# A change to a kernel

A Trainium2 kernel in raw Bass. Each change is traced through the code before it is run; then its result is given, and at the end why.

## The inputs

From the reference program:

~~~python
D_MODEL = 1024
BATCH = 1
SEQ = 256
DEPTH = 2
DEC_BATCH = 8
DEC_SEQ = 4
PAST_LEN = 2048
PAGE_SIZE = 128
N_AB_LAYERS = (DEPTH + 1) // 2
N_C_LAYERS = DEPTH // 2
H_A = 8
N_A = 64
C_A = H_A * N_A
W_LORA = 64
A_LORA = 64
G_LORA = 128
A_SHIFT_COLS = 3 * C_A + W_LORA + A_LORA + G_LORA
RWKV_GN_EPS = 64e-5
H_B = 4
DK_B = 128
DV_B = 128
C_B = H_B * DV_B
RET_CHUNK = 128
ROPE_THETA = 10000.0
RET_GN_EPS = 1e-5
AB_COLS = A_SHIFT_COLS + 2 * H_B * DK_B + 2 * C_B
H_C = 8
DK_C = 128
DV_C = 128
C_C = H_C * DV_C
CONV_W = 4
GDN_CHUNK = 64
N_QKV_C = 2 * H_C * DK_C + C_C
C_COLS = N_QKV_C + 2 * H_C + C_C
D_FF = 2816
LN_EPS = 1e-5
DEEPNORM_ALPHA = (2 * DEPTH) ** 0.25
DEEPNORM_BETA = (8 * DEPTH) ** -0.25
kernel_name = 'rwkv7_retnet_gdn_macaron_deepnorm_step'
~~~

The reference program's inputs, by name, type and shape:

~~~text
x_prompt: float32 [1, 256, 1024]
x_sample: float32 [8, 4, 1024]
state_rwkv_shift: float32 [1, 8, 1792]
state_rwkv: float32 [1, 8, 8, 64, 64]
state_ret: float32 [1, 8, 4, 128, 128]
state_gdn_conv: float32 [1, 8, 3, 3072]
state_gdn: float32 [1, 8, 8, 128, 128]
ln_g: float32 [2, 3, 1024]
ln_b: float32 [2, 3, 1024]
ffn_w_gate: float32 [2, 2, 1024, 2816]
ffn_w_up: float32 [2, 2, 1024, 2816]
ffn_w_down: float32 [2, 2, 2816, 1024]
ab_w_in: float32 [1, 1024, 3840]
ab_w_out: float32 [1, 1024, 1024]
rwkv_mu: float32 [1, 1792]
rwkv_w0: float32 [1, 512]
rwkv_w2: float32 [1, 64, 512]
rwkv_a0: float32 [1, 512]
rwkv_a2: float32 [1, 64, 512]
rwkv_g2: float32 [1, 128, 512]
rwkv_k_k: float32 [1, 512]
rwkv_k_a: float32 [1, 512]
rwkv_r_k: float32 [1, 8, 64]
rwkv_gn_g: float32 [1, 512]
rwkv_gn_b: float32 [1, 512]
ret_gn_g: float32 [1, 512]
ret_gn_b: float32 [1, 512]
gdn_w_in: float32 [1, 1024, 4112]
gdn_conv_w: float32 [1, 4, 3072]
gdn_A_log: float32 [1, 8]
gdn_dt_bias: float32 [1, 8]
gdn_norm_g: float32 [1, 128]
gdn_w_out: float32 [1, 1024, 1024]
~~~

## The kernel

This version passes the check below. Parts that the changes do not touch are left out, as marked.

~~~python
from contextlib import ExitStack
import numpy as np
import concourse.bass as bass
from concourse import mybir
F32 = mybir.dt.float32
F32R = mybir.dt.float32r
ALU = mybir.AluOpType
ACT = mybir.ActivationFunctionType
P = 128
D = 1024
DT = D // P
SEQ, DB, DS = 256, 8, 4
NS = DB * DS
T = SEQ + NS
F = 2816
FT = F // P
ALPHA = 4.0 ** 0.25
# ... lines 18 to 21 left out
LEVELS = 6
# ... lines 23 to 31 left out
RAW, SPL = 4, 2
# ... lines 33 to 42 left out
WARM = 16
ZA_ORDER = [12, 13, 4, 5, 6, 7, 0, 1, 2, 3, 8, 9, 10, 11]
ZPW = 1 + SEQ + DB * 5
def layout_constants():
# ... lines 47 to 67 left out
    first = np.zeros(T, bool)
    first[0:SEQ:CH] = True
    first[SEQ::DS] = True
    allc["scan"] = np.tile(np.where(first, 0.0, 1.0)[None], (P, 1))
# ... lines 72 to 98 left out
    for group in (allc, ab, gd):
        at, parts = 0, []
        for k, v in group.items():
# ... lines 102 to 109 left out
PCOLS = {}
_at = 0
for _n, _w in (("ln_g", 48), ("ln_b", 48), ("mu", ZA), ("w0", 4), ("a0", 4), ("kk", 4), ("ka", 4), ("rk", 4),
               ("gng", 4), ("gnb", 4), ("rgg", 4), ("rgb", 4), ("conv", 4 * QKV), ("ng", 1), ("alog", 1),
               ("dtb", 1)):
# ... lines 115 to 120 stand in the diff
    jobs = []
    def norm(n):
        jobs.extend([("mean", n), ("var", n)])
    def invert(tag):
        for l in range(1, LEVELS):
# ... lines 126 to 189 left out
def bank_of(key):
    return JOBS[key] % JOB_BANKS
def uses_before(key):
    return JOBS[key] // JOB_BANKS
def stage_table():
    table, unit, uses = {}, 0, [0, 0, 0, 0]
    for name, kind, n in STAGES:
        table[name] = (kind, n, unit, list(uses))
        for k in range(n):
            if kind != "down" or k % 2 == 0:
# ... lines 200 to 202 left out
TABLE, UNITS, _ = stage_table()
FIRST_UNIT = {}
for _name, (_kind, _n, _u, _) in TABLE.items():
# ... lines 206 to 209 left out
for _name, _kind, _n in STAGES:
    if _kind == "down":
# ... lines 212 to 214 left out
        W1_ROW[_name] = _a
        _a += _n
N_W1, N_W2 = _a, _b
PHASES = ["ffn0", "norm0", "ab0", "norm1", "ffn1", "norm2", "ffn2", "norm3", "gdn0", "norm4", "ffn3", "norm5"]
PHASE_STAGES = {ph: ([f"up{ph[3]}", f"down{ph[3]}"] if ph[:3] == "ffn" else []) for ph in PHASES}
# ... lines 220 to 225 stand in the diff
M_COLS = 25728
A_Z, A_KT, A_BATCH = 0, 0, 1152
A_A, A_CUM, A_EIN, A_EE = 4736, 5888, 7040, 8192
A_LD, A_KK, A_TB, A_GATE = 9344, 10496, 11648, 12800
A_NAT, A_XK, A_GT, A_H, A_S, A_PC, A_LC, A_SH = 13952, 18560, 21632, 22656, 23680, 24704, 24752, 24880
# ... lines 231 to 236 left out
def delta_kernel(nc, a):
    ctx = ExitStack()
    with ctx:
        def sb(name, cols, dt=F32):
            return ctx.enter_context(nc.sbuf_tensor(name, [P] + list(cols), dt))
        _sems = {}
        def sem(name):
            if name not in _sems:
                _sems[name] = ctx.enter_context(nc.semaphore(name))
            return _sems[name]
        raw = [sb(f"raw{i}", [UW2]) for i in range(RAW)]
        whi = [sb(f"whi{i}", [UW2], F32R) for i in range(SPL)]
# ... lines 249 to 257 stand in the diff
        cst = sb("cst", [CONST_ALL.shape[1]])
        mixc = sb("mixc", [3240])
        par = sb("par", [NPAR])
# ... lines 261 to 268 stand in the diff
        gemm = [ctx.enter_context(nc.psum_tensor(f"gemm{i}", [P, 512], F32)) for i in range(4)]
        jobb = [ctx.enter_context(nc.psum_tensor(f"job{i}", [P, 512], F32)) for i in range(JOB_BANKS)]
        raw_in = [sem(f"raw_in{i}") for i in range(RAW)]
        hi_ready, lo_ready = sem("hi_ready"), sem("lo_ready")
        unit_done = sem("unit_done")
        bank_free = [sem(f"bank_free{i}") for i in range(4)]
        filled = [sem(f"filled{i}") for i in range(JOB_BANKS)]
        drained = [sem(f"drained{i}") for i in range(JOB_BANKS)]
        x_hi, x_lo = sem("x_hi"), [sem("x_lo_even"), sem("x_lo_odd")]
        hid_hi, hid_lo = sem("hid_hi"), sem("hid_lo")
        def C(name, rows=slice(0, P)):
            at, w = CAT[name]
            src = mixc if name in MIX_NAMES else cst
            return src[rows, at:at + w]
        def pc(name, i=0, rows=slice(0, P)):
            at, _ = PCOLS[name]
            return par[rows, at + i:at + i + 1]
        def m(at, *dims, rows=slice(0, P)):
            n = int(np.prod(dims))
            ap = M[rows, at:at + n]
            names = "abcd"[:len(dims)]
            if len(dims) == 1:
                return ap
            return ap.rearrange("p (" + " ".join(names) + ") -> p " + " ".join(names),
                                **dict(zip(names, dims)))
        def full(key):
            return filled[bank_of(key)], uses_before(key) + 1
        def empty(key):
            return drained[bank_of(key)], uses_before(key)
        def out(key):
            return drained[bank_of(key)], uses_before(key) + 1
        def stage_read(eng, stage):
            kind, n, u0, use = TABLE[stage]
            for b in range(4):
                mine = sum(1 for k in range(n) if k % 4 == b and (kind != "down" or k % 2 == 0))
                if mine:
                    eng.wait_ge(bank_free[b], use[b] + mine)
        def wait_count(eng, s, count):
            if not isinstance(count, int) or count > 0:
                eng.wait_ge(s, count)
        def low_parts(eng, ops, version, first, src):
            for d in range(first, DT, 2):
                eng.wait_ge(x_hi, DT * version + d + 1)
                ops.tensor_tensor(xlo[:, d, :], src(d), xhi[:, d, :].bitcast(F32), ALU.subtract
                                  ).then_inc(x_lo[first], 1)
        def bc(ap, dim, n):
            v = ap.unsqueeze(dim)
            shape = list(v.shape)
            shape[dim] = n
            return v.to_broadcast(shape)
        def units(eng, n, body, peel=False, loop=True):
            loops = max((n - 2) // 4, 0) if loop else 0
            first = 1 if peel and loops else 0
            for j in range(4 * first):
                body(0, j)
            if loops > first:
                with eng.Fori(first, loops) as i:
                    for j in range(4):
                        body(i, j)
            for k in range(4 * loops, n):
                body(k // 4, k % 4)
# ... lines 330 to 376 left out
        def ab_tensor(pe, env):
            start, stage = env["start"], env["stage"]
            def fin(ins, key):
                ins.then_inc(filled[bank_of(key)], 1)
# ... lines 381 to 385 left out
            def behind(k):
# ... lines 387 to 608 left out
            def behind_zb(k):
# ... lines 610 to 612 left out
                elif 2 <= k <= 9:
                    t = k - 2
                    pe.wait_ge(bank_free[t % 4], zb_use[t % 4] + t // 4 + 1)
# ... lines 616 to 626 left out
                elif k == 13:
                    pe.wait_ge(bank_free[3], zb_use[3] + 3)
                    for b in range(3):
                        pe.wait_ge(bank_free[b], zb_use[b] + 3)
# ... lines 631 to 691 left out
        def invert_tensor(pe, start, fin, tag, tm, tt, ym, am):
            for l in range(1, LEVELS):
                last = l == LEVELS - 1
# ... lines 695 to 720 left out
        def ab_scalar(act, env):
# ... lines 722 to 724 left out
            def copy(key, dst, src, scale=1.0):
                nc.scalar.activation(dst, src, ACT.Copy, scale=scale).then_inc(drained[bank_of(key)], 1)
            def rows_in(i, j, u0, use):
# ... lines 728 to 731 left out
                act.wait_ge(unit_done, u0 + k + 1)
                nc.scalar.activation(a_zp[:, t, 1:1 + SEQ], gemm[j][:, 0:SEQ], ACT.Copy)
                nc.scalar.activation(a_zp[:, t, 1 + SEQ:ZPW].rearrange("p (b s) -> p b s", s=5)[:, :, 1:5],
                                     gemm[j][:, SEQ:T].rearrange("p (b s) -> p b s", s=DS), ACT.Copy
                                     ).then_inc(bank_free[j], 1)
# ... lines 737 to 740 left out
                elif k in (4, 5, 6):
                    name, dst, bias = (("lora_w", a_ld, "w0"), ("lora_a", a_a, "a0"), ("gate", a_gate, None))[k - 4]
                    for t in range(4):
                        act.wait_ge(*full((name, t)))
                        src = jb((name, t), T)
                        if bias:
                            nc.scalar.activation(dst[:, t, :], src, ACT.Sigmoid, bias=pc(bias, t)
                                                 ).then_inc(drained[bank_of((name, t))], 1)
# ... lines 749 to 753 left out
                elif k == 10:
                    nc.scalar.activation(m(A_TB, 1152), m(A_TB, 1152), ACT.Exp, scale=-0.5).then_inc(sem("knorm"), 1)
# ... lines 756 to 762 left out
            nc.scalar.activation(m(A_CUM, 1152), m(A_CUM, 1152), ACT.Exp, scale=-1.0).then_inc(sem("ecum"), 1)
# ... lines 764 to 807 left out
            def between_zb(i, j, u0, use):
                k = 4 * i + j
                if k >= 12:
                    act.wait_ge(unit_done, u0 + k + 1)
                    nc.scalar.activation(b_z[:, k, :], gemm[j][:, 0:T], ACT.Silu).then_inc(bank_free[j], 1)
                if k == 1:
                    for t in range(4):
                        key = ("gnv", t)
                        act.wait_ge(*full(key))
                        nc.scalar.activation(a_rs[:, t, :], jb(key, T), ACT.Ln, bias=C("eps")[:, 2:3], scale=1.0 / 64
                                             ).then_inc(drained[bank_of(key)], 1)
                elif k == 2:
                    act.wait_ge(*out(("gnv", 3)))
                    nc.scalar.activation(a_rs, a_rs, ACT.Exp, scale=-0.5).then_inc(sem("gn_rstd"), 1)
# ... lines 822 to 845 left out
            def ret_ln(h):
                key = ("rgv", h)
                act.wait_ge(*full(key))
                nc.scalar.activation(b_rt[:, h, :], jb(key, T), ACT.Ln, bias=C("eps")[:, 3:4], scale=1.0 / P
                                     ).then_inc(drained[bank_of(key)], 1)
# ... lines 851 to 854 left out
            nc.scalar.activation(r[:, 0:1152], r[:, 0:1152], ACT.Exp, scale=-0.5).then_inc(sem("rg_rstd"), 1)
            act.wait_ge(sem("y_rwkv"), 1)
            for d in range(DT):
# ... lines 858 to 860 left out
                nc.scalar.activation(xhi[:, d, :], src, ACT.Copy).then_inc(x_hi, 1)
            env["stage"]("abo", env["idle"])
        def invert_scalar(act, tag, ym):
            for l in range(1, LEVELS):
                for j in range(2):
                    for c in range(2):
                        key = ("Y", tag, j, c, l)
                        act.wait_ge(*full(key))
                        nc.scalar.activation(ym[j][half(c)], jobb[bank_of(key)][half(c)].rearrange(
                            "p (h t) -> p h t", h=8), ACT.Copy).then_inc(drained[bank_of(key)], 1)
# ... lines 871 to 1143 left out
        def invert_vector(dve, tag, tm, tt):
            for l in range(1, LEVELS):
                last = l == LEVELS - 1
# ... lines 1147 to 1293 left out
        def gdn_tensor(pe, env):
            start, stage = env["start"], env["stage"]
# ... lines 1296 to 1511 left out
        def gdn_scalar(act, env):
# ... lines 1513 to 1515 left out
            def done(ins, key):
                ins.then_inc(drained[bank_of(key)], 1)
            def copy(key, dst, src, scale=1.0):
                done(nc.scalar.activation(dst, src, ACT.Copy, scale=scale), key)
            def beta(i, j, u0, use):
                act.wait_ge(unit_done, u0 + 1)
                act.wait_ge(sem("const_gd_in"), 16)
                nc.scalar.activation(rows_b, gemm[0][0:HC, 0:T], ACT.Sigmoid)
                nc.scalar.activation(rows_g, gemm[0][R32, 0:T], ACT.Identity, bias=pc("dtb", 0, R32)
                                     ).then_inc(bank_free[0], 1)
            def conv_out(k, slot):
                act.wait_ge(sem("conv"), k * 4 + 4)
                nc.scalar.activation(g_c[:, k, 0:SEQ], g_acc[:, slot, 0:SEQ], ACT.Silu)
                nc.scalar.activation(g_c[:, k, SEQ:T].rearrange("p (b s) -> p b s", s=DS), acc_sample(slot),
                                     ACT.Silu).then_inc(sem("conv_out"), 1)
            def conv_in(k0, behind):
                def consume(i, j, u0, use):
                    k = i * 4 + (k0 + j)
                    act.wait_ge(unit_done, i * 4 + (u0 + j + 1))
                    nc.scalar.activation(g_raw[:, k, 3:3 + SEQ], gemm[j][:, 0:SEQ], ACT.Copy)
                    nc.scalar.activation(g_raw[:, k, 3 + SEQ:PADW].rearrange("p (b s) -> p b s", s=7)[:, :, 3:7],
                                         gemm[j][:, SEQ:T].rearrange("p (b s) -> p b s", s=DS), ACT.Copy
                                         ).then_inc(bank_free[j], 1)
# ... lines 1539 to 1554 left out
            def gate(i, j, u0, use):
                k = 4 * i + j
                act.wait_ge(unit_done, u0 + k + 1)
                nc.scalar.activation(g_zg[:, k, :], gemm[j][:, 0:T], ACT.Copy).then_inc(bank_free[j], 1)
# ... lines 1559 to 1561 left out
                elif k in (2, 3):
                    act.wait_ge(sem("qk_ln"), k - 1)
                    nc.scalar.activation(g_l2[k - 2], g_l2[k - 2], ACT.Exp, scale=-0.5).then_inc(sem("qk_root"), 1)
                elif k == 4:
                    act.wait_ge(sem("g_diff"), 2)
                    for dif in (*g_ym, q_e):
                        nc.scalar.activation(dif, dif, ACT.Exp, scale=-1.0).then_inc(sem("g_dexp"), 1)
# ... lines 1569 to 1582 left out
            def logs(n):
# ... lines 1584 to 1586 left out
                done(nc.scalar.activation(dst, jb(key, w).rearrange("p (h t) -> p h t", h=HC), ACT.Ln,
                                          bias=C("eps")[:, 4:5], scale=1.0 / P), key)
# ... lines 1589 to 1593 left out
            nc.scalar.activation(rows_e, rows_e, ACT.Ln, bias=C("eps", R32)[:, 5:6]).then_inc(sem("soft"), 1)
# ... lines 1595 to 1604 left out
            nc.scalar.activation(g_zg, g_zg, ACT.Silu).then_inc(sem("gated"), 1)
# ... lines 1606 to 1610 left out
            for l in range(1, LEVELS):
# ... lines 1612 to 1620 left out
                elif l == 3:
                    key = ("dsvk", 0)
                    act.wait_ge(*full(key))
                    for n, (dst, col) in enumerate(((q_xv, 0), (q_kd, 2))):
                        for g in range(2):
                            at = (2 * n + g) * P
                            ins = nc.scalar.activation(dst[:, g, :], jb(key)[:, at:at + P], ACT.Copy,
                                                       scale=q_tok[:, col, g:g + 1])
# ... lines 1629 to 1667 left out
            nc.scalar.activation(g_rms, g_rms, ACT.Exp, scale=-0.5).then_inc(sem("rms"), 1)
            act.wait_ge(sem("gdn_s_stored0"), 64)
            for d in range(DT):
                act.wait_ge(sem("y_gdn"), d // 4 + 1)
                nc.scalar.activation(xhi[:, d, :], g_c[:, 16 + d, :], ACT.Copy).then_inc(x_hi, 1)
# ... lines 1673 to 1676 left out
        def gdn_vector(dve, env):
# ... lines 1678 to 1681 left out
            def read(ins, key):
                ins.then_inc(drained[bank_of(key)], 1)
            def none(i, j, u0, use):
                pass
            def conv(k0, behind):
                def consume(i, j, u0, use):
                    k = i * 4 + (k0 + j)
                    dve.wait_ge(bank_free[j], i + (use[j] + 1))
# ... lines 1690 to 1722 left out
            for lo, hi, n in ((0, SEQ, CH), (SEQ, T, DS)):
                a_ = rows_g[:, lo:hi].rearrange("p (c s) -> p c s", s=n)
                o_ = rows_e[:, lo:hi].rearrange("p (c s) -> p c s", s=n)
                V.tensor_tensor(o_, a_[:, :, n - 1:n].to_broadcast([HC, (hi - lo) // n, n]), a_,
                                ALU.subtract).then_inc(sem("rows"), 1)
            dve.wait_ge(sem("rows"), 2)
            for n, src in enumerate((rows_b, rows_g, rows_e)):
                rows = slice(0, HC) if n == 0 else R32
                own = C("sel8", rows).rearrange("p (h c) -> p h c", h=HC)[:, :, 0:NS]
                V.tensor_tensor(q_rows[n], bc(src[:, J2], 1, HC), own, ALU.mult).then_inc(sem("rows4"), 1)
# ... lines 1733 to 1747 left out
            def between(i, j, u0, use):
                k = 4 * i + j
                if k == 1:
# ... lines 1751 to 1757 left out
                    for g in range(2):
                        V.tensor_scalar(q_a[:, g, :].rearrange("p (h t) -> p h t", h=4), g_gb[:, hs(g), J2],
                                        q_tok[:, 1, g:g + 1], None, ALU.subtract).then_inc(sem("g_sub"), 1)
# ... lines 1761 to 1815 left out
            def by_sequence(g):
# ... lines 1817 to 1820 left out
                V.tensor_tensor(q_um, bc(q_u[:, g, :], 1, DB), bc(C("seqs"), 2, P), ALU.mult).then_inc(sem("q_um"), 1)
# ... lines 1822 to 1828 left out
            def gate(n):
# ... lines 1830 to 1832 left out
                dve.wait_ge(sem("gated"), 1)
# ... lines 1834 to 1838 left out
            for l in range(1, LEVELS):
# ... lines 1840 to 1853 left out
                for j in range(2):
# ... lines 1855 to 1859 left out
                    else:
                        V.tensor_tensor(g_tm4[:, 2 * j:2 * j + 2], g_tm4[:, 2 * j:2 * j + 2],
                                        bc(g_tok[:, 0, 2 * j:2 * j + 2, :], 3, CH), ALU.mult).then_inc(sem("g_tb"), 1)
# ... lines 1863 to 1908 left out
        def gdn_pool(pool, env):
# ... lines 1910 to 1929 left out
            for j in range(2):
                pool.wait_ge(sem("g_dexp"), j + 1)
                G.tensor_tensor(g_lt4[:, 2 * j:2 * j + 2], m(G_BATCH + 3072, 4, 4, CH)[:, 2 * j:2 * j + 2],
                                bc(g_tok[:, 0, 2 * j:2 * j + 2, :], 3, CH), ALU.mult).then_inc(sem("g_weighed"), 1)
# ... lines 1934 to 1936 left out
            G.tensor_tensor(q_aq, q_e, bc(C("up4b"), 1, 2), ALU.mult).then_inc(sem("q_up"), 1)
# ... lines 1938 to 1966 left out
            for h in range(4):
                G.tensor_tensor(g_s0[h], g_s0[h], bc(g_egc[:, h, 4:12], 2, P), ALU.mult).then_inc(sem("s0_scaled"), 1)
# ... lines 1969 to 1972 left out
            for ck in range(1, 4):
                for e in range(2):
                    pool.wait_ge(*out(("dKV", ck - 1, e)))
                    pool.wait_ge(*full(("dO", ck - 1, e)))
                    G.tensor_tensor(g_s[ck % 2][:, e], g_s[(ck + 1) % 2][:, e], bc(g_egc[:, e::2, ck], 2, P), ALU.mult
# ... lines 1978 to 1982 left out
            for h in range(4, 8):
                G.tensor_tensor(g_s0[h], g_s0[h], bc(g_egc[:, h, 4:12], 2, P), ALU.mult).then_inc(sem("s0_scaled"), 1)
# ... lines 1985 to 1994 left out
        block = ctx.enter_context(nc.Block())
        phases = PHASES
        @block.sync
        def _(sp):
            for st in [s for ph in phases for s in PHASE_STAGES[ph]]:
                kind, n, u0, _ = TABLE[st]
                src, row, w = (a["w2"], W2_ROW[st], UW2) if kind == "down" else (a["w1"], W1_ROW[st], UW1)
                def load(i, j, u0=u0, src=src, row=row, w=w):
                    sp.wait_ge(lo_ready, i * 4 + (u0 + j - RAW + 1))
                    slot = (u0 + j) % RAW
                    sp.dma_start(raw[slot][:, 0:w], src[i * 4 + (row + j)]).then_inc(raw_in[slot], 16)
                if u0 == 0:
                    for j in range(4):
                        sp.dma_start(raw[j][:, 0:w], src[row + j]).then_inc(raw_in[j], 16)
                    with sp.Fori(1, n // 4) as i:
                        for j in range(4):
                            sp.wait_ge(lo_ready, i * 4 + (j - RAW + 1))
                            sp.dma_start(raw[j][:, 0:w], src[i * 4 + (row + j)]).then_inc(raw_in[j], 16)
                else:
# ... lines 2014 to 2020 stand in the diff
            return UW2 if FIRST_UNIT[unit][1] == "down" else UW1
        def last_unit():
            st = [s for ph in phases for s in PHASE_STAGES[ph]][-1]
            return TABLE[st][2] + TABLE[st][1]
        def next_width(u0, kind, i, j):
            if not isinstance(i, int):
                return UW2 if kind == "down" else UW1
            u = u0 + 4 * i + j + 2
            return width(u) if u < last_unit() else 0
        def left_to_norm(name, i, j):
            return name in NORM_STAGE.values() and isinstance(i, int) and 4 * i + j == TABLE[name][1] - 1
        def second_unit(n):
            u = TABLE[NORM_STAGE[n]][2] + TABLE[NORM_STAGE[n]][1] + 1
            return u if u < last_unit() else None
        def split_hi(act, i, c, w):
            act.wait_ge(raw_in[c % RAW], (i + (c // 4 + 1)) * 16)
            if c >= SPL:
                act.wait_ge(unit_done, i * 4 + (c - SPL + 1))
            nc.scalar.activation(whi[c % SPL][:, 0:w], raw[c % RAW][:, 0:w], ACT.Copy).then_inc(hi_ready, 1)
        def split_lo(dve, i, c, w):
            dve.wait_ge(hi_ready, i * 4 + (c + 1))
            nc.vector.tensor_tensor(wlo[c % SPL][:, 0:w], raw[c % RAW][:, 0:w],
                                    whi[c % SPL][:, 0:w].bitcast(F32), ALU.subtract).then_inc(lo_ready, 1)
        @block.tensor
        def _(pe):
            at = [0]
            def start(key):
                assert JOBS[key] == at[0], (key, at[0])
# ... lines 2049 to 2056 stand in the diff
                    if kind == "down":
                        bank, parts, f0 = gemm[j - j % 2], 11, 11 * (j % 2)
# ... lines 2059 to 2066 stand in the diff
                        wait_count(pe, bank_free[j], i + use[j])
                    for q in range(parts):
                        w = slice(q * P, (q + 1) * P)
                        first = q == 0 and f0 == 0
# ... lines 2071 to 2092 stand in the diff
                bank = start(("mean", n))
                pe.wait_ge(sem("summed"), n + 1)
                pe.matmul(bank[:, 0:T], C("mean"), xsum[:], start=True, stop=False)
# ... lines 2096 to 2101 stand in the diff
                    mm = pe.matmul(bank[:, 0:T], C("mean"), x[:, d, :], start=(d == 0), stop=(d == DT - 1))
                mm.then_inc(filled[bank_of(("var", n))], 1)
                keep_warm(n)
            env = dict(start=start, stage=stage)
# ... lines 2106 to 2112 stand in the diff
                elif kind == "ab":
                    ab_tensor(pe, env)
                elif kind == "gdn":
                    gdn_tensor(pe, env)
        @block.scalar
        def _(act):
            chain = [0]
            def link(ins):
                chain[0] += 1
                ins.then_inc(sem("act_chain"), 1)
                act.wait_ge(sem("act_chain"), chain[0])
            def stage(name, consume):
                kind, n, u0, use = TABLE[name]
                def body(i, j):
                    w = next_width(u0, kind, i, j)
                    if kind not in SPLIT_FIRST:
                        consume(i, j, u0, use)
                    if w and not left_to_norm(name, i, j):
                        split_hi(act, i, u0 + j + 2, w)
                    if kind in SPLIT_FIRST:
                        consume(i, j, u0, use)
                units(act, n, body, peel=u0 == 0 or kind in SPLIT_FIRST, loop=kind not in WRITTEN_OUT)
            def silu(i, j, u0, use):
                if j % 2 == 0:
# ... lines 2137 to 2143 stand in the diff
                nc.scalar.activation(act_scratch[:, 0:1], act_scratch[:, 1:2], func)
            def norm(n):
# ... lines 2146 to 2165 stand in the diff
                    else:
                        nc.scalar.activation(x[:, d, :], r3[:, d, :], ACT.Identity, bias=b).then_inc(sem("x_new"), 1)
                if f"norm{n}" != phases[-1]:
                    for d in range(DT):
                        nc.scalar.activation(x[:, d, :], r3[:, d, :], ACT.Identity, bias=pc("ln_b", n * DT + d)
                                             ).then_inc(sem("x_new"), 1)
            for q in range(2):
                act.dma_start(x[:, 4 * q:4 * q + 4, :], a["x"][:, 4 * q:4 * q + 4, :]).then_inc(sem(f"x_in{q}"), 16)
            for q in range(2):
                split_hi(act, 0, q, UW1)
                act.wait_ge(sem(f"x_in{q}"), 16)
                for d in range(4 * q, 4 * q + 4):
                    nc.scalar.activation(xhi[:, d, :], x[:, d, :], ACT.Copy).then_inc(x_hi, 1)
            act.wait_ge(sem("scratch_set"), 1)
            env = dict(link=link, stage=stage, idle=idle)
            for ph in phases:
# ... lines 2182 to 2188 stand in the diff
                elif kind == "ab":
                    ab_scalar(act, env)
                elif kind == "gdn":
                    gdn_scalar(act, env)
        @block.vector
        def _(dve):
            chain = [0]
            def link(ins):
                chain[0] += 1
                ins.then_inc(sem("dve_chain"), 1)
                dve.wait_ge(sem("dve_chain"), chain[0])
            def stage(name, consume):
                kind, n, u0, use = TABLE[name]
                def body(i, j):
                    w = next_width(u0, kind, i, j)
                    if kind not in SPLIT_FIRST:
                        consume(i, j, u0, use)
                    if w and not left_to_norm(name, i, j):
                        split_lo(dve, i, u0 + j + 2, w)
                    if kind in SPLIT_FIRST:
                        consume(i, j, u0, use)
                units(dve, n, body, peel=u0 == 0 or kind in SPLIT_FIRST, loop=kind not in WRITTEN_OUT)
            def gated(ffn):
                def consume(i, j, u0, use):
                    if j % 2 == 1:
                        h = j // 2
# ... lines 2215 to 2229 stand in the diff
                    nc.vector.scalar_tensor_tensor(out=r3[:, d, :], in0=x[:, d, :], scalar=scale,
# ... lines 2231 to 2240 stand in the diff
                                                  ALU.subtract)
                    if d < DT - 1:
# ... lines 2243 to 2255 stand in the diff
                        dve.wait_ge(x_hi, DT * X_VERSION[n] + d + 1)
                        nc.vector.scalar_tensor_tensor(out=xlo[:, d, :], in0=r3[:, d, :],
                                                       scalar=pc("ln_b", n * DT + d),
                                                       in1=xhi[:, d, :].bitcast(F32), op0=ALU.add,
                                                       op1=ALU.subtract).then_inc(x_lo[d % 2], 1)
            for q in range(2):
                split_lo(dve, 0, q, UW1)
                dve.wait_ge(sem(f"x_in{q}"), 16)
                for d in (4 * q, 4 * q + 2):
                    dve.wait_ge(x_hi, d + 1)
                    nc.vector.tensor_tensor(xlo[:, d, :], x[:, d, :], xhi[:, d, :].bitcast(F32), ALU.subtract
                                            ).then_inc(x_lo[0], 1)
            env = dict(link=link, stage=stage, residual=residual)
# ... lines 2269 to 2276 stand in the diff
                    ab_vector(dve, env)
                elif kind == "gdn":
                    gdn_vector(dve, env)
# ... lines 2280 to 2285 stand in the diff
                ins.then_inc(sem("pool_chain"), 1)
                pool.wait_ge(sem("pool_chain"), chain[0])
            def sum_tiles(n):
                kind, _, _, use = TABLE[NORM_STAGE[n]]
                for d in range(DT - 1):
                    bank = 2 * (d % 2) if kind == "down" else d % 4
                    pool.wait_ge(bank_free[bank], use[bank] + (d // 2 if kind == "down" else d // 4) + 1)
                    if d == 0:
                        continue
                    ins = nc.gpsimd.tensor_tensor(xsum[:], r3[:, 0, :] if d == 1 else xsum[:], r3[:, d, :], ALU.add)
                    if d < DT - 2:
                        link(ins)
                ins.then_inc(sem("summed"), 1)
            def split_hidden(ffn):
# ... lines 2300 to 2306 stand in the diff
                                            ALU.subtract).then_inc(hid_lo, 1)
# ... lines 2308 to 2313 stand in the diff
            pool.dma_start(mixc[:, 0:CONST_AB.shape[1]], a["const_ab"]).then_inc(sem("const_in"), 16)
            pool.dma_start(par[:], a["par"]).then_inc(sem("const_in"), 16)
            pool.dma_start(g2w2, a["lora"]).then_inc(sem("const_in"), 16)
            for ph in phases:
# ... lines 2318 to 2323 stand in the diff
                        pool.wait_ge(sem("stored"), 80)
                    if n == 1 and "gdn0" in phases:
                        pool.dma_start(mixc[:, 0:CONST_GD.shape[1]], a["const_gd"]).then_inc(sem("const_gd_in"), 16)
                elif kind == "ab":
                    ab_pool(pool, env)
# ... lines 2329 to 2341 left out
def lay_out(i):
# ... lines 2343 to 2346 left out
    for name, kind, n in STAGES:
        if kind == "up":
# ... lines 2349 to 2351 left out
        elif kind == "down":
# ... lines 2353 to 2375 left out
    par = np.zeros((P, NPAR), f)
# ... lines 2377 to 2379 left out
    put("ln_g", _tiles(i["ln_g"].reshape(-1)))
    put("ln_b", _tiles(i["ln_b"].reshape(-1)))
# ... lines 2382 to 2426 left out
~~~

## The check

Each version is built for the chip and then run in the instruction-level simulator with its race detector on. The run must end, and the outputs must be finite and agree with the reference within bounds. A version can fail by a data race, a semaphore race, a deadlock, NaN or inf, wrong values, a read of memory that it has not written, or a refusal by the build. The simulator fills memory that was never written with NaN and refuses most reads of bytes that still belong to an earlier tile.

## Change 1, to the kernel above

~~~diff
--- before.py
+++ after.py
@@ -115,6 +115,7 @@
     PCOLS[_n] = (_at, _w)
     _at += _w
 NPAR = _at
+LN_B = PCOLS["ln_b"][0]
 JOB_BANKS = 4
 NAT_ORDER = (0, 3, 1, 2)
 def plan_jobs():
@@ -220,6 +221,8 @@
 PHASE_STAGES["ab0"] = ["za", "zb", "abo"]
 PHASE_STAGES["gdn0"] = ["ba", "qk", "v", "zg", "gdo"]
 NORM_STAGE = {0: "down0", 1: "abo", 2: "down1", 3: "down2", 4: "gdo", 5: "down3"}
+LATE_SCALE = {1: 1, 2: 2, 4: 3}
+TX = T + 2
 X_VERSION = {0: 1, 1: 3, 2: 4, 3: 5, 4: 7}
 FFN_VERSION = {0: 0, 1: 3, 2: 4, 3: 7}
 MIX_NAMES = {"blk", "id64", "rot", "cos", "sin", "rdec", "rdec4", "zeta", "zeta4", "xi", "xi4", "sel8"}
@@ -249,9 +252,11 @@
         wlo = [sb(f"wlo{i}", [UW2], F32R) for i in range(SPL)]
         x = sb("x", [DT, T])
         with ExitStack() as region:
-            xhi = region.enter_context(nc.sbuf_tensor("xhi", [P, DT, T], F32R))
-            xlo = region.enter_context(nc.sbuf_tensor("xlo", [P, DT, T], F32R))
-        s0_space = sb("s0_space", [2 * DT * T])
+            xhi_all = region.enter_context(nc.sbuf_tensor("xhi", [P, DT, TX], F32R))
+            xlo_all = region.enter_context(nc.sbuf_tensor("xlo", [P, DT, TX], F32R))
+        xhi, xlo = xhi_all[:, :, 0:T], xlo_all[:, :, 0:T]
+        s0_space = sb("s0_space", [2 * DT * TX])
+        rstd = sb("rstd", [TX])
         xsum = sb("xsum", [T])
         act_scratch = sb("act_scratch", [2])
         r = sb("r", [DT * T])
@@ -261,8 +266,9 @@
         with ExitStack() as region:
             hhi = region.enter_context(nc.sbuf_tensor("hhi", [P, FT, T], F32R))
             hlo = region.enter_context(nc.sbuf_tensor("hlo", [P, FT, T], F32R))
-            sg = region.enter_context(nc.sbuf_tensor("sg", [P, 2, T], F32))
+            sg = region.enter_context(nc.sbuf_tensor("sg", [P, 2, TX], F32))
             hb = region.enter_context(nc.sbuf_tensor("hb", [P, 2, T], F32))
+            ub = region.enter_context(nc.sbuf_tensor("ub", [P, 2, TX], F32))
         M = ctx.enter_context(nc.sbuf_tensor("M", [P, M_COLS], F32))
         r3 = r[:].rearrange("p (d t) -> p d t", d=DT)
         kr = r[:].rearrange("p (t x s) -> p t x s", t=4, x=2)
@@ -2014,7 +2020,7 @@
                     units(sp, n, load)
             n = int(phases[-1][-1])
             for q in range(2):
-                sp.wait_ge(sem("x_new"), DT * n + 4 * q + 4)
+                sp.wait_ge(sem("x_new"), DT * (n - len(LATE_SCALE)) + 4 * q + 4)
                 sp.dma_start(a["y"][:, 4 * q:4 * q + 4, :], x[:, 4 * q:4 * q + 4, :]).then_inc(sem("y_stored"), 16)
             sp.wait_ge(sem("y_stored"), 32)
         def width(unit):
@@ -2049,8 +2055,12 @@
                 at[0] += 1
                 wait_count(pe, *empty(key))
                 return jobb[bank_of(key)]
-            def stage(name, version, behind=None):
+            def stage(name, version, behind=None, late=None):
                 kind, n, u0, use = TABLE[name]
+                w_ = T if late is None else TX
+                if late is not None:
+                    var_bank = start(("var", late))
+                    k_ = sorted(LATE_SCALE).index(late) + 1
                 def body(i, j):
                     pe.wait_ge(lo_ready, i * 4 + (u0 + j + 1))
                     s = (u0 + j) % SPL
@@ -2059,8 +2069,11 @@
                         hi, lo = hhi, hlo
                     else:
                         bank, parts, f0 = gemm[j], 8, 0
-                        hi, lo = xhi, xlo
+                        hi, lo = xhi_all, xlo_all
                     first_unit = isinstance(i, int) and i == 0 and j == 0
+                    if first_unit and late is not None:
+                        pe.wait_ge(sem("bias_hi"), k_)
+                        pe.wait_ge(sem("bias_lo"), k_)
                     if kind == "down" and isinstance(i, int) and i == 0 and j < 2:
                         pe.wait_ge(hid_lo, FT * version + 11 * (j + 1))
                     if kind != "down" or j % 2 == 0:
@@ -2071,22 +2084,27 @@
                         last = q == parts - 1 and (kind != "down" or j % 2 == 1)
                         if first_unit and kind != "down":
                             pe.wait_ge(x_hi, DT * version + q + 1)
-                        pe.matmul(bank[:, 0:T], whi[s][:, w], hi[:, f0 + q, :], start=first, stop=False)
-                        pe.matmul(bank[:, 0:T], wlo[s][:, w], hi[:, f0 + q, :], start=False, stop=False)
+                        pe.matmul(bank[:, 0:w_], whi[s][:, w], hi[:, f0 + q, 0:w_], start=first, stop=False)
+                        pe.matmul(bank[:, 0:w_], wlo[s][:, w], hi[:, f0 + q, 0:w_], start=False, stop=False)
                         if first_unit and kind != "down":
                             pe.wait_ge(x_lo[q % 2], DT // 2 * version + q // 2 + 1)
-                        mm = pe.matmul(bank[:, 0:T], whi[s][:, w], lo[:, f0 + q, :], start=False, stop=last)
+                        mm = pe.matmul(bank[:, 0:w_], whi[s][:, w], lo[:, f0 + q, 0:w_], start=False, stop=last)
+                        if first_unit and late is not None:
+                            pe.wait_ge(sem("squared"), DT * late + q + 1)
+                            sq = pe.matmul(var_bank[:, 0:T], C("mean"), x[:, q, :], start=q == 0, stop=q == DT - 1)
+                            if q == DT - 1:
+                                sq.then_inc(filled[bank_of(("var", late))], 1)
                     mm.then_inc(unit_done, 1)
                     if behind:
                         behind(4 * i + j)
                 units(pe, n, body, peel=True, loop=kind not in WRITTEN_OUT)
-            def keep_warm(n):
+            def keep_warm(n, count=WARM):
                 if f"norm{n}" == phases[-1]:
                     return
                 names = [name for name, _, _ in STAGES]
                 bank_use = TABLE[names[names.index(NORM_STAGE[n]) + 1]][3][0]
                 wait_count(pe, bank_free[0], bank_use)
-                for _ in range(WARM):
+                for _ in range(count):
                     pe.matmul(gemm[0][:, 0:T], C("mean"), xsum[:], start=True, stop=True)
             def norm(n):
                 pe.wait_ge(sem("const_in"), 64)
@@ -2096,6 +2114,9 @@
                 stage_read(pe, NORM_STAGE[n])
                 pe.matmul(bank[:, 0:T], C("mean"), r3[:, DT - 1, :], start=False, stop=True
                           ).then_inc(filled[bank_of(("mean", n))], 1)
+                if n in LATE_SCALE:
+                    keep_warm(n, 4)
+                    return
                 bank = start(("var", n))
                 for d in range(DT):
                     pe.wait_ge(sem("squared"), DT * n + d + 1)
@@ -2106,7 +2127,7 @@
             for ph in phases:
                 kind, n = ph[:-1], int(ph[-1])
                 if kind == "ffn":
-                    stage(f"up{n}", FFN_VERSION[n])
+                    stage(f"up{n}", FFN_VERSION[n], late={v: k for k, v in LATE_SCALE.items()}.get(n))
                     stage(f"down{n}", n)
                 elif kind == "norm":
                     norm(n)
@@ -2137,7 +2158,16 @@
                     act.wait_ge(unit_done, i * 4 + (u0 + j + 1))
                     if j == 0 or j == 2:
                         wait_count(act, bank_free[j + 1], i + use[j + 1])
-                    nc.scalar.activation(sg[:, j // 2, :], gemm[j][:, 0:T], ACT.Silu).then_inc(bank_free[j], 1)
+                    nc.scalar.activation(sg[:, j // 2, 0:T], gemm[j][:, 0:T], ACT.Silu).then_inc(bank_free[j], 1)
+            def late_stage(name, k):
+                kind, n, u0, use = TABLE[name]
+                def body(i, j):
+                    split_hi(act, i, u0 + j + 2, next_width(u0, kind, i, j))
+                    if j % 2 == 0:
+                        act.wait_ge(bank_free[j], i + (use[j] + 1))
+                        o = sg[:, j // 2, 0:T]
+                        nc.scalar.activation(o, o, ACT.Silu, bias=sg[:, j // 2, T:T + 1]).then_inc(sem("gate_on"), 1)
+                units(act, n, body, peel=True)
             def idle(i, j, u0, use):
                 pass
             def preload(func):
@@ -2146,20 +2176,30 @@
                 if n == 0:
                     act.wait_ge(sem("const_in"), 64)
                 preload(ACT.Sqrt)
+                late = n in LATE_SCALE
+                if late:
+                    split_hi(act, 0, second_unit(n), width(second_unit(n)))
+                    nc.scalar.activation(xhi_all[:, :, T:TX], bc(par[:, LN_B + DT * n:LN_B + DT * n + DT], 2, 2), ACT.Copy
+                                         ).then_inc(sem("bias_hi"), 1)
                 for d in range(DT):
                     if d < DT - 1:
                         act.wait_ge(sem("centred"), (DT - 1) * n + d + 1)
                     else:
                         act.wait_ge(*out(("mean", n)))
+                    if late:
+                        nc.scalar.activation(xhi[:, d, :], r3[:, d, :], ACT.Copy, scale=pc("ln_g", n * DT + d)
+                                             ).then_inc(x_hi, 1)
                     nc.scalar.activation(x[:, d, :], r3[:, d, :], ACT.Square).then_inc(sem("squared"), 1)
-                if second_unit(n):
+                if second_unit(n) and not late:
                     split_hi(act, 0, second_unit(n), width(second_unit(n)))
                 act.wait_ge(*full(("var", n)))
                 eps = C("eps")[:, (0 if n in (1, 4) else 1):][:, 0:1]
-                nc.scalar.activation(m(0, T), jobb[bank_of(("var", n))][:, 0:T], ACT.Sqrt,
+                nc.scalar.activation(rstd[:, 0:T], jobb[bank_of(("var", n))][:, 0:T], ACT.Sqrt,
                                      bias=eps).then_inc(drained[bank_of(("var", n))], 1)
+                if late:
+                    return
                 for d in range(DT):
-                    act.wait_ge(sem("scaled"), DT * n + d + 1)
+                    act.wait_ge(sem("scaled"), DT * (n - sum(k < n for k in LATE_SCALE)) + d + 1)
                     b = pc("ln_b", n * DT + d)
                     if f"norm{n}" != phases[-1]:
                         nc.scalar.activation(xhi[:, d, :], r3[:, d, :], ACT.Identity, bias=b).then_inc(x_hi, 1)
@@ -2182,7 +2222,10 @@
                 kind, n = ph[:-1], int(ph[-1])
                 if kind == "ffn":
                     preload(ACT.Silu)
-                    stage(f"up{n}", silu)
+                    if n == 0:
+                        stage("up0", silu)
+                    else:
+                        late_stage(f"up{n}", n - 1)
                     stage(f"down{n}", idle)
                 elif kind == "norm":
                     norm(n)
@@ -2215,15 +2258,36 @@
                         dve.wait_ge(unit_done, i * 4 + (u0 + j + 1))
                         dve.wait_ge(bank_free[j - 1], i + (use[j - 1] + 1))
                         wait_count(dve, hid_lo, i * 2 + FT * ffn)
-                        nc.vector.tensor_tensor(hb[:, h, :], sg[:, h, :], gemm[j][:, 0:T],
+                        nc.vector.tensor_tensor(hb[:, h, :], sg[:, h, 0:T], gemm[j][:, 0:T],
                                                 ALU.mult).then_inc(bank_free[j], 1)
                 return consume
-            def residual(scale, kind):
+            def late_stage(name, k):
+                kind, n, u0, use = TABLE[name]
+                V = nc.vector
+                def body(i, j):
+                    h = j // 2
+                    dve.wait_ge(unit_done, i * 4 + (u0 + j + 1))
+                    if j % 2 == 0:
+                        wait_count(dve, sem("hidden"), i * 2 + (FT * k + h - 1))
+                        V.tensor_tensor(sg[:, h, :], gemm[j][:, 0:TX], rstd[:], ALU.mult).then_inc(bank_free[j], 1)
+                    else:
+                        V.tensor_tensor(ub[:, h, :], gemm[j][:, 0:TX], rstd[:], ALU.mult).then_inc(bank_free[j], 1)
+                    split_lo(dve, i, u0 + j + 2, next_width(u0, kind, i, j))
+                    if j % 2 == 1:
+                        dve.wait_ge(bank_free[j], i + (use[j] + 1))
+                        dve.wait_ge(sem("gate_on"), i * 2 + (FT * k + h + 1))
+                        wait_count(dve, hid_lo, i * 2 + (FT * (k + 1) + h - 1))
+                        V.scalar_tensor_tensor(out=hb[:, h, :], in0=ub[:, h, 0:T], scalar=ub[:, h, T:T + 1],
+                                               in1=sg[:, h, 0:T], op0=ALU.add, op1=ALU.mult).then_inc(sem("hidden"), 1)
+                units(dve, n, body, peel=True)
+            def residual(scale, kind, late=None):
                 def consume(i, j, u0, use):
                     if kind == "down":
                         if j % 2 == 0:
                             return
                         bank, d = j - 1, i * 2 + j // 2
+                        if late is not None:
+                            dve.wait_ge(sem("x_late"), d + (DT * late + 1))
                     else:
                         bank, d = j, i * 4 + j
                     dve.wait_ge(unit_done, i * 4 + (u0 + j + 1))
@@ -2231,10 +2295,23 @@
                                                    in1=gemm[bank][:, 0:T], op0=ALU.mult,
                                                    op1=ALU.add).then_inc(bank_free[bank], 1)
                 return consume
+            def unscaled_low(n, d):
+                dve.wait_ge(x_hi, DT * X_VERSION[n] + d + 1)
+                nc.vector.scalar_tensor_tensor(out=xlo[:, d, :], in0=r3[:, d, :], scalar=pc("ln_g", n * DT + d),
+                                               in1=xhi[:, d, :].bitcast(F32), op0=ALU.mult, op1=ALU.subtract
+                                               ).then_inc(x_lo[d % 2], 1)
             def norm(n, stage_name):
                 if n == 0:
+                    dve.wait_ge(sem("scale_set"), 1)
                     dve.wait_ge(sem("const_in"), 64)
                 stage_read(dve, stage_name)
+                late = n in LATE_SCALE
+                if late:
+                    split_lo(dve, 0, second_unit(n), width(second_unit(n)))
+                    k_ = sorted(LATE_SCALE).index(n) + 1
+                    dve.wait_ge(sem("bias_hi"), k_)
+                    nc.vector.tensor_tensor(xlo_all[:, :, T:TX], bc(par[:, LN_B + DT * n:LN_B + DT * n + DT], 2, 2),
+                                            xhi_all[:, :, T:TX].bitcast(F32), ALU.subtract).then_inc(sem("bias_lo"), 1)
                 dve.wait_ge(*full(("mean", n)))
                 for d in range(DT):
                     ins = nc.vector.tensor_tensor(r3[:, d, :], r3[:, d, :], jobb[bank_of(("mean", n))][:, 0:T],
@@ -2243,13 +2320,20 @@
                         ins.then_inc(sem("centred"), 1)
                     else:
                         ins.then_inc(drained[bank_of(("mean", n))], 1)
+                    if late and d > 0:
+                        unscaled_low(n, d - 1)
+                if late:
+                    unscaled_low(n, DT - 1)
+                    dve.wait_ge(*out(("var", n)))
+                    link(nc.vector.reciprocal(rstd[:, 0:T], rstd[:, 0:T]))
+                    return
                 if second_unit(n):
                     split_lo(dve, 0, second_unit(n), width(second_unit(n)))
                 dve.wait_ge(*out(("var", n)))
-                link(nc.vector.reciprocal(m(T, T), m(0, T)))
+                link(nc.vector.reciprocal(rstd[:, 0:T], rstd[:, 0:T]))
                 for d in range(DT):
                     nc.vector.scalar_tensor_tensor(out=r3[:, d, :], in0=r3[:, d, :], scalar=pc("ln_g", n * DT + d),
-                                                   in1=m(T, T), op0=ALU.mult, op1=ALU.mult
+                                                   in1=rstd[:, 0:T], op0=ALU.mult, op1=ALU.mult
                                                    ).then_inc(sem("scaled"), 1)
                 if f"norm{n}" != phases[-1]:
                     for d in range(DT):
@@ -2269,8 +2353,11 @@
             for ph in phases:
                 kind, n = ph[:-1], int(ph[-1])
                 if kind == "ffn":
-                    stage(f"up{n}", gated(n))
-                    stage(f"down{n}", residual(2.0 * ALPHA, "down"))
+                    if n == 0:
+                        stage("up0", gated(n))
+                    else:
+                        late_stage(f"up{n}", n - 1)
+                    stage(f"down{n}", residual(2.0 * ALPHA, "down", n - 1 if n else None))
                 elif kind == "norm":
                     norm(n, NORM_STAGE[n])
                 elif kind == "ab":
@@ -2280,6 +2367,7 @@
         @block.gpsimd
         def _(pool):
             nc.gpsimd.memset(act_scratch[:], 1.0).then_inc(sem("scratch_set"), 1)
+            nc.gpsimd.memset(rstd[:], 1.0).then_inc(sem("scale_set"), 1)
             chain = [0]
             def link(ins):
                 chain[0] += 1
@@ -2300,7 +2388,10 @@
                 use = TABLE[f"up{ffn}"][3]
                 def tile(i, h):
                     f = i * 2 + h
-                    pool.wait_ge(bank_free[2 * h + 1], i + (use[2 * h + 1] + 1))
+                    if ffn == 0:
+                        pool.wait_ge(bank_free[2 * h + 1], i + (use[2 * h + 1] + 1))
+                    else:
+                        pool.wait_ge(sem("hidden"), f + (FT * (ffn - 1) + 1))
                     nc.gpsimd.tensor_copy(hhi[:, f, :], hb[:, h, :]).then_inc(hid_hi, 1)
                     pool.wait_ge(hid_hi, f + (FT * ffn + 1))
                     nc.gpsimd.tensor_tensor(hlo[:, f, :], hb[:, h, :], hhi[:, f, :].bitcast(F32),
@@ -2308,6 +2399,12 @@
                 with pool.Fori(0, FT // 2) as i:
                     tile(i, 0)
                     tile(i, 1)
+            def late_x(ffn):
+                n = {v: k for k, v in LATE_SCALE.items()}[ffn]
+                for d in range(DT):
+                    link(nc.gpsimd.tensor_tensor(x[:, d, :], r3[:, d, :], rstd[:, 0:T], ALU.mult))
+                    nc.gpsimd.tensor_scalar(x[:, d, :], x[:, d, :], pc("ln_g", n * DT + d), pc("ln_b", n * DT + d),
+                                            ALU.mult, ALU.add).then_inc(sem("x_late"), 1)
             env = dict(link=link)
             low_parts(pool, nc.gpsimd, 0, 1, lambda d: x[:, d, :])
             pool.dma_start(cst[:], a["const"]).then_inc(sem("const_in"), 16)
@@ -2318,6 +2415,8 @@
                 kind, n = ph[:-1], int(ph[-1])
                 if kind == "ffn":
                     split_hidden(n)
+                    if n > 0:
+                        late_x(n)
                 elif kind == "norm":
                     sum_tiles(n)
                     if n == 1:
~~~

### Trace

**Step 1, the hunks in order.**
- Constants: `LN_B`, `LATE_SCALE` {1:1, 2:2, 4:3}, `TX` = 290.
- SBUF: `xhi_all`/`xlo_all` are [8, 290] with `xhi`/`xlo` as views. `s0_space` is 2·8·290, `rstd` is [290], `sg` is widened, and `ub` is new in the region under `M`.
- SP: the `x_new` wait drops by 3·DT.
- PE: up1, up2 and up3 run 290 columns, wait on `bias_hi`/`bias_lo`, and carry the variance matmuls inside their first unit. The late norm returns early after 4 warm matmuls.
- ACT: `late_stage` (silu in place, `gate_on`). The late norm writes bias columns, `xhi` and squares. The Sqrt goes to `rstd`.
- DVE: `late_stage` (`hidden`), `unscaled_low`, the `x_late` wait and `rstd` in place.
- Pool: memset of `rstd` (`scale_set`), the `hidden` wait and `late_x`.

**Step 2, layout.** `xhi_all` plus `xlo_all` take 2·2320 = 4640 columns, and `s0_space` takes the same 4640, so the reused space matches. Under `M`: 6336 + 6336 + 580 + 576 + 580 = 14408 columns, below 25728. Outside `M` the growth is 128 B for `s0_space` and 1160 B for `rstd`, small. The width of `cst` is left out, so no total can be formed.

**Step 3, algebra.** Columns 288 and 289 of the moving operand hold `ln_b` as hi plus lo. `bc(par[...8 columns], 2, 2)` gives [P,8,2], matching `xhi_all[:, :, T:TX]`. The product is W(g·r3) in columns 0:288 and W·b in 288:290. Multiplying by `rstd`, whose tail is 1.0, gives the scaled part and the unchanged bias. Silu adds `sg[..T:T+1]`; the other half adds `ub[..T:T+1]` and multiplies. This equals the old form. Each output stays at 290 of 512 columns, within a bank.

**Step 4, tail of `rstd`.** Could the memset overwrite the first Sqrt? DVE waits `scale_set` in norm 0 before `centred`, and ACT waits `centred` before its Sqrt. Later writes cover only 0:T, so the tail stays 1.0. Ordered.

**Step 5, job order.** PE issues mean1 in `norm`, then `start(("var", late))` at the head of up1. `plan_jobs` pushes mean then var, and the warm matmuls take no job, so the assert holds. Mean and var fall in different banks, so DVE reading mean while PE writes var does not collide.

**Step 6, can the first late unit hang?** PE needs `lo_ready` for u0, which the previous stage's second-to-last body gives. `left_to_norm` leaves only u0+1, which the late norm issues first. That `split_hi` waits `unit_done >= u0`, meaning the whole previous stage. ACT then issues `bias_hi`; DVE answers with `bias_lo`. For each q, PE needs `x_hi`, `x_lo` and `squared`. ACT gives `x_hi` and `squared` from `centred`. DVE gives `x_lo` for d-1 after centring d, and for 7 before it waits `out(var)`. ACT waits `full(var)` only after all eight squares. No cycle is formed.

**Step 7, versions.** `x_hi` gets 8 increments and each `x_lo` gets 4 per late norm, as before. `X_VERSION` 3, 4, 7 agrees with `FFN_VERSION` 3, 4, 7.

**Step 8, reading r3 behind a DVE write.** The Trainium skill warns that DVE program order does not make such a read safe. `unscaled_low` waits `x_hi`, and ACT issued that only after `centred`, or `out(mean)` for d = 7. The in-place reciprocal is followed by `link`.

**Step 9, bias columns against older accesses.** In norm 2, PE's up1 reads of columns 288:290 precede ACT's `unit_done >= u0`. In norm 4, ACT already waited `gdn_s_stored0` 64 before its first `xhi` write in gdn. DVE writes the low columns after `bias_hi`.

**Step 10, `late_stage` counts.** Up has 44 units: static 0 to 3, Fori 1 to 9, static 40 to 43.
- i=0, h=0, k=0: the `hidden` wait is -1, skipped. h=1 gives 0, skipped.
- i=5, h=1: the wait is 10, and the earlier use of slot 1 is tile 9, the tenth increment.
- ffn2, i=0, h=0: 22+0-1 = 21, the count after tile 20, the last user of slot 0.
- `hid_lo` waits 22(k+1)+2i+h-1. For ffn1, i=1, h=0 that is 23, tile 0 of this ffn.
- `gate_on` waits 2i+22k+h+1, the gate just made.

The rewrite of `ub[h]` comes after the even body's `hidden` wait, which covers the last reader of `ub[h]`. Its read waits `bank_free[j]`, incremented by its write.

**Step 11, cross waits in the body.** ACT runs split u+2, then silu after DVE's `bank_free`. DVE multiplies first, then waits `hi_ready`. On odd j, DVE waits `gate_on`, issued by ACT during the even body. PE's unit j+2 needs only `lo_ready`. At k = 43 `next_width` gives the down width, and left-to-norm does not apply to up.

**Step 12, late x.** Pool waits all 22 `hidden`, which follow Sqrt and thus the PE reads of the squares. `link` orders the product before the in-place `tensor_scalar`; [P,1] fp32 scalars suit it. Residual waits `x_late >= 8·late+d+1`, so r3[d] is overwritten only after Pool read it, and x is complete. `split_hidden` never waits on down, so no cycle appears. The next norm's `rstd` write follows the eighth `x_late` through DVE and `centred`.

**Step 13, counts of unscaled norms.** `scaled`: n=0 gives 0, n=3 gives 8, n=5 gives 16. `x_new` at SP: 8·2+4 = 20 and 24, of 24 in total. Printed lines contain no other waiter; the left-out mixer lines cannot be checked.

**Step 14, new bytes under `M`.** `ub` spans about columns 13830 to 14410, touching `A_NAT` at 13952. Could an output store from ab still read them when DVE writes `ub` in up1? Only Pool waits `stored` 80, and DVE's first `ub` write does not wait on Pool after that. Which ranges are stored is left out. Compute readers are finished, since the norm follows abo. Their place in the gdn layout is likewise left out. This stays open.

**Step 15, operand legality.** Widths of 290 are even for float32r. ACT Copy with a per-partition scale is already used in gdn. No Pool operand is in PSUM. DVE's two-input operations on a bank take one PSUM input.

**Step 16, weighing.** No printed line yields a failure. The riskiest new access is the `ub`/`sg` slot reuse, closed by the `hidden` wait with `FT * k + h - 1`. The residue is the store overlap of step 14 and the unseen space total. The forecast is a pass.

Verdict before the run: it passes the check (chance of passing: 77 in 100).

### Result

The version passed the check. It also gave the right result on a Trainium2 chip.

## Why change 1 passed

A near version deadlocked:

~~~text
DeadlockException: Deadlock detected!
simulate(): machine quiescent with 61 timeline(s) still parked — deadlock:
  core 0 I-11530: parked on SemWait { wait: SyncWait { sync_type: semaphore, id: 119, ant_name: Some("x_hi"), wait_mode: sem_ge_imm, wait_value: Some(41), wait_reg: None }, receive_overhead_ns: 7 }
  core 0 I-13065: parked on SemWait { wait: SyncWait { sync_type: semaphore, id: 220, ant_name: Some("conv_rows"), wait_mode: sem_ge_imm, wait_value: Some(1), wait_reg: None }, receive_overhead_ns: 8 }
[cut]
~~~

From that version to this one:

~~~diff
--- before.py
+++ after.py
@@ -2200,5 +2200,5 @@
                     return
                 for d in range(DT):
-                    act.wait_ge(sem("scaled"), DT * n + d + 1)
+                    act.wait_ge(sem("scaled"), DT * (n - sum(k < n for k in LATE_SCALE)) + d + 1)
                     b = pc("ln_b", n * DT + d)
                     if f"norm{n}" != phases[-1]:
~~~

A late norm returns on DVE before the loop that increments `sem("scaled")`, so only norms 0, 3 and 5 raise it, eight each, 24 in all. ACT's later norms must count those only. `DT * (n - sum(k < n for k in LATE_SCALE)) + d + 1` waits 1 to 8 in norm 0, 9 to 16 in norm 3 and 17 to 24 in norm 5.

The near version kept `DT * n + d + 1`. Norm 3 then waits for 25 while `scaled` can reach only 16: 8 from norm 0 and 8 from norm 3. ACT stops before it writes any `xhi` tile of norm 3. The message shows a wait for `x_hi` 41, which is `DT * 5 + 1` with `X_VERSION[3]` = 5. I-11530 is likely DVE's low-part wait in norm 3, or PE's first wait of the next stage. I-13065, on `conv_rows`, is likely a later gdn wait behind the same stop; its lines are left out. The printed message does not show the `scaled` wait itself, so that root comes from the code.

The rule is in the code: a cumulative wait must not exceed the increments that its producer can issue by then. SP's `DT * (n - len(LATE_SCALE)) + 4 * q + 4` obeys it too, 20 and 24 of 24.

The trace in hindsight. The forecast was right. Step 13 decided it: its bases 0, 8 and 16 for `scaled`, and 20 and 24 of 24 for `x_new`, recount correctly. It did not spell out that the old formula would ask for 25 in norm 3, and step 16 ranked the slot reuse as riskier. One statement is false: step 11 says that PE's unit j+2 needs only `lo_ready`, but PE also runs `wait_count(pe, bank_free[j], i + use[j])` for its bank. DVE's multiply four units earlier raises that count, so the conclusion of no hang stands. Steps 2 and 14 left the space total and the `ub` overlap with left-out store ranges open. The build accepted the space, and the race detector reported no overlap race. The simulator pass alone does not settle that overlap for a chip; the chip run gave the right result.

To carry over. When some trips of a phase stop incrementing a cumulative semaphore, recount every later wait on it, across all engines, as the number of trips that still increment; check the first full trip after a skipped one.
